# A change to a kernel

A Trainium2 kernel in raw Bass. Each change is traced through the code before it is run; then its result is given, and at the end why.

## The inputs

From the reference program:

~~~python
D_MODEL = 1024
BATCH = 1
SEQ = 512
DEPTH = 2
GRID_W = 64
CTX_LEN = 256
N_MIXERS = 2
D_FF = 4 * D_MODEL
N_MOD = 6
NORM_EPS = 1e-6
MLA_HEADS = 8
MLA_NOPE = 128
MLA_ROPE = 64
MLA_V = 128
MLA_Q_RANK = 384
MLA_KV_RANK = 256
ROPE_BASE = 10000.0
Q_BLOCK = 128
GLA_HEADS = 4
GLA_DK = D_MODEL // 2 // GLA_HEADS
GLA_DV = D_MODEL // GLA_HEADS
GLA_GATE_RANK = 16
GLA_TAU = 16.0
GLA_CHUNK = 64
N_MIXERS_2 = 4
DN_ALPHA = (2.0 * DEPTH) ** 0.25
DN_BETA = (8.0 * DEPTH) ** -0.25
LN_EPS = 1e-5
GDN_HEADS = 8
GDN_DK = D_MODEL // GDN_HEADS
GDN_DV = D_MODEL // GDN_HEADS
GDN_CONV = 4
GDN_CHUNK = 64
RET_HEADS = 4
RET_DK = D_MODEL // RET_HEADS
RET_DV = 2 * D_MODEL // RET_HEADS
RET_CHUNK = 128
RET_ROPE_BASE = 10000.0
GMLP_CHUNK = 128
GMLP_WIDTH = 2 * D_MODEL
GMLP_GROUPS = 8
SB_HEADS = 16
SB_DH = D_MODEL // SB_HEADS
SB_BLOCK = 128
FFN_HIDDEN = ((8 * D_MODEL // 3 + 255) // 256) * 256
FFN_CONV = 3
F32 = jnp.float32
_drawn_inputs = setup_inputs
def setup_inputs(seed=0):
    out = dict(first_inputs(seed))
    for name, value in second_inputs(seed + 1).items():
        if name != "x":
            out[name + "_2"] = value
    return out
def setup_inputs(seed=0):
    import zlib
    import numpy as np
    out = dict(_drawn_inputs(seed))
    spreads = {}
    factors = {'mla_g_q': 8.0,
     'mla_g_kv': 5.35,
     'gla_b_gate': 3.069,
     'gla_g_o': 51.139,
     'cond_b_2': 34.928,
     'ada_b_2': 4.539,
     'ffn_conv_b_2': 8.0,
     'gdn_norm_w_2': 21.352}
    for name, (base, spread) in spreads.items():
        noise = np.random.default_rng([zlib.crc32(name.encode()), seed]).standard_normal(out[name].shape)
        drawn = base * np.exp(spread * noise) if base else spread * noise
        out[name] = jnp.asarray(drawn.astype(out[name].dtype))
    for name, factor in factors.items():
        out[name] = (out[name] * factor).astype(out[name].dtype)
    return out
~~~

## The kernel

This version passes the check below. Parts that the changes do not touch are left out, as marked.

~~~python
import numpy as np
import concourse.bass as bass
from concourse import mybir
from contextlib import ExitStack
ACT = mybir.ActivationFunctionType
ALU = mybir.AluOpType
F32 = mybir.dt.float32
U32 = mybir.dt.uint32
XY = mybir.AxisListType.XY
P = 128
D = 1024
DB = D // P
CTX, SEQ = 256, 512
T = CTX + SEQ
HALF = T // 2
FF = 4096
FFB = FF // P
HID = 2816
HIDB = HID // P
MLA_H, NOPE, ROPE, Q_RANK, KV_RANK = 8, 128, 64, 384, 256
GLA_H, GLA_DV, GATE_RANK = 4, 256, 16
GDN_H = 8
RET_H, RET_DV = 4, 512
ALPHA = (2.0 * 2) ** 0.25
QT, KT = T // P, T // P
LT = SEQ // P
LEVELS = [1, 2, 4, 8, 16, 32, 64]
VEC = {}
# ... lines 29 to 40 left out
VEC_TILES = _rows // P
STAGES = [
# ... lines 43 to 49 left out
    ("ret_head", 4, 4, 12), ("ret_out", 1, 4, 8),
    ("ffn1_up", 11, 2, 2), ("ffn1_down", 4, 2, 2),
]
GROUP0, UNIT0, GROUPS, UNITS = {}, {}, {}, {}
_g = _u = 0
for _s, _n, _gi, _ui in STAGES:
    GROUP0[_s], UNIT0[_s], GROUPS[_s], UNITS[_s] = _g, _u, _gi, _ui
    _g, _u = _g + _n * _gi, _u + _n * _ui
    assert _gi % 2 == 0 and _ui % 2 == 0
MOD_W = 256
MOD_Q = DB // 2
MOD_CHUNKS = 6 * D // MOD_W
MOD_IT, MOD_UNIT = MOD_CHUNKS // 4, MOD_CHUNKS // 8
MOD_AT = 512 - 96
NORMS = {}
_b = 0
for _k, (_s, _n) in enumerate([
    ("h0", 8), ("cq", 3), ("ckv", 2), ("y0", 8), ("h0m", 8), ("y0m", 8),
    ("h1", 8), ("y1", 8), ("h1m", 8), ("y1m", 8),
    ("ln0", 8), ("ln0f", 8), ("ln1", 8), ("ln1f", 8),
]):
    NORMS[_s] = (_k, _b, _n)
    _b += _n
class Steps:
    def __init__(self, eng, sem):
        self.eng, self.sem, self.n, self.it, self.per, self.local = eng, sem, 0, None, 0, 0
    def did(self, ins):
        ins.then_inc(self.sem, 1)
        if self.it is None:
            self.n += 1
        else:
            self.local += 1
    def settle(self):
        v = self.n if self.it is None else self.it * self.per + (self.n + self.local)
        self.eng.wait_ge(self.sem, v)
    def enter(self, it, per):
        self.it, self.per, self.local = it, per, 0
    def leave(self, iterations):
        assert self.local == self.per, (self.local, self.per)
        self.n, self.it = self.n + iterations * self.per, None
def first_and_second_block(nc, A, out):
    ctx = ExitStack()
    with ctx:
        def sb(name, shape, dt=F32):
            return ctx.enter_context(nc.sbuf_tensor(name, shape, dt))
        def sem(name):
            return ctx.enter_context(nc.semaphore(name))
# ... lines 97 to 100 left out
        base_tab = sb("base_tab", [P, 2 * P])
        ident, ones = base_tab[:, 0:P], base_tab[:, P:2 * P]
        tab = sb("tab", [P, 2048])
        cols = sb("cols", [P, VEC_TILES, P])
        cs = sb("cs", [P, DB, 3])
# ... lines 106 to 108 left out
        sq = sb("sq", [P, 2, T])
        rstd = sb("rstd", [P, T])
        gate1 = sb("gate1", [P, DB, 2, GATE_RANK])
        gate2 = sb("gate2", [GATE_RANK, 2, P])
# ... lines 113 to 116 left out
        acc = ctx.enter_context(nc.psum_tensor("acc", [P, 2, 2, 512], F32))
        sc = ctx.enter_context(nc.psum_tensor("sc", [P, 2, 2, 512], F32))
        at = [0]
        def carve(*shape):
            n = int(np.prod(shape))
            a = arena[:, at[0]:at[0] + n]
            at[0] += n
            assert at[0] <= FFB * T, at[0]
            if len(shape) == 1:
                return a
            names = " ".join(f"a{i}" for i in range(len(shape)))
            return a.rearrange(f"p ({names}) -> p {names}", **{f"a{i}": s for i, s in enumerate(shape)})
# ... lines 129 to 203 left out
        r_raw = carve(2, 2, SEQ)
        r_sqr = r_raw.rearrange("p a b n -> p (a b) n")
        r_tmp = carve(2, SEQ)
        r_rot = carve(2, 2, SEQ)
        r_v = carve(LT, RET_DV)
        r_gate = carve(4, SEQ)
        r_s = carve(LT, SEQ)
        r_o = carve(4, SEQ)
        r_out = carve(16, SEQ)
        mod_w = tab[:, 0:1024].rearrange("p (s k n) -> p s k n", s=2, k=2)
        mod_acc = tab[:, 1024:2048].rearrange("p (s v n) -> p s v n", s=2, v=2)
        mod_psum = sc[:, 1, 1, :]
        rot2, dup, rotdup = tab[:, 0:P], tab[0:64, P:2 * P], tab[0:64, 2 * P:3 * P]
        rcos, rsin = tab[:, 384:384 + SEQ], tab[:, 896:896 + SEQ]
        keep64, tri_fb = tab[:, 0:T], tab[:, T:T + 2 * P]
        lvl_mask = [tab[:, l * P:(l + 1) * P] for l in range(7)]
        causal, last_row, keep128 = tab[:, 896:1024], tab[:, 1024:1152], tab[:, 1152:1664]
        const_in = sem("const_in")
        x_in = sem("x_in")
        gate1_in, ab_in = sem("gate1_in"), sem("ab_in")
# ... lines 224 to 226 left out
        w_loaded = [sem(f"w_loaded{s}") for s in range(2)]
        w_used = sem("w_used")
        acc_ready = sem("acc_ready")
        acc_free = [sem(f"acc_free{s}") for s in range(2)]
        dve_step, act_step = sem("dve_step"), sem("act_step")
        vec_turned, cols_ready = sem("vec_turned"), sem("cols_ready")
        x_turned, x_moved = sem("x_turned"), sem("x_moved")
        c_ready, e_ready = sem("c_ready"), sem("e_ready")
        ada_done, mod_ready = sem("ada_done"), sem("mod_ready")
        mod_loaded = [sem(f"mod_loaded{s}") for s in range(2)]
        mod_used = [sem(f"mod_used{s}") for s in range(2)]
        mod_summed = sem("mod_summed")
        x_ready = sem("x_ready")
        n_sq, n_used = sem("n_sq"), sem("n_used")
        n_std = sem("n_std")
        n_mul, h_ready = sem("n_mul"), sem("h_ready")
        n_mean, n_cent = sem("n_mean"), sem("n_cent")
        lat_ready, krope_ready = sem("lat_ready"), sem("krope_ready")
        qrope_ready, s_ready = sem("qrope_ready"), sem("s_ready")
        p_max, p_exp, p_ready = sem("p_max"), sem("p_exp"), sem("p_ready")
# ... lines 247 to 258 left out
        def unit(stage, j):
            return acc[:, (UNIT0[stage] + j) % 2]
        def flat(a):
            return a.rearrange("p a n -> p (a n)")
        def halves(a):
            return a.rearrange("p (h n) -> p h n", h=2)
        def chunks(a):
            return a.rearrange("p e (c n) -> p (e c) n", n=P)
        def loaded(eng, stage, it, j):
            g = GROUP0[stage] + j
            eng.wait_ge(w_loaded[g % 2], 16 * (g // 2 + 1) + it * (8 * GROUPS[stage]))
            return g % 2
        def finished(eng, stage, it, j):
            eng.wait_ge(acc_ready, UNIT0[stage] + j + 1 + it * UNITS[stage])
        def emptied(eng, stage, it, j):
            u = UNIT0[stage] + j
            eng.wait_ge(acc_free[u % 2], u // 2 + 1 + it * (UNITS[stage] // 2))
        def claim(eng, stage, it, j):
            u = UNIT0[stage] + j
            if u >= 2:
                eng.wait_ge(acc_free[u % 2], u // 2 + it * (UNITS[stage] // 2))
        def free(ins, stage, j):
            ins.then_inc(acc_free[(UNIT0[stage] + j) % 2], 1)
        def col(name, i):
            t, r, _ = VEC[name]
            return cols[:, t, r + i:r + i + 1]
        def vec(name, i, n):
            t, r, _ = VEC[name]
            return cols[:, t, r + i:r + i + n]
        def dyncol(name, i):
            t, r, _ = VEC[name]
            return cols[:, t, bass.ds(i + r, 1)]
        def piece(phase, it, i, q, by=1):
            return by * ((MOD_CHUNKS * phase + i) * (MOD_Q // 2) + q // 2 + 1) + it * (by * MOD_IT * MOD_Q // 2)
        rows = lambda a: a.rearrange("(r p) -> r p", p=P)
        rows2 = lambda a: a.rearrange("l (r p) -> (l r) p", p=P)
        rows3 = lambda a: a.rearrange("l i (r p) -> (l i r) p", p=P)
        vec_sources = [
            ("ada_b", rows2(A["ada_b"])), ("c", rows2(A["c"])), ("c_ctx", rows(A["c_ctx"])), ("c_2", rows2(A["c_2"])),
            ("cond_b", rows(A["cond_b_2"])), ("ada_b_2", rows2(A["ada_b_2"])), ("ln_g_2", rows3(A["ln_g_2"])),
            ("norm_g", rows3(A["norm_g"])), ("ln_b_2", rows3(A["ln_b_2"])), ("mla_g_q", rows2(A["mla_g_q"])),
            ("mla_g_kv", rows2(A["mla_g_kv"])), ("gla_b_gate", rows3(A["gla_b_gate"])), ("gla_g_o", rows2(A["gla_g_o"])),
            ("gdn_norm_w", rows(A["gdn_norm_w_2"])), ("conv_w0", rows2(A["ffn_conv_w_2"][0])),
            ("conv_b", rows2(A["ffn_conv_b_2"])), ("conv_w1", rows2(A["ffn_conv_w_2"][1])),
            ("gdn_conv_w", rows2(A["gdn_conv_w_2"])),
        ]
        consts = 16 * (1 + len(vec_sources))
        vec_rows = [max(VEC[n][1] + VEC[n][2] for n, _ in vec_sources if VEC[n][0] == t) for t in range(VEC_TILES)]
        block = ctx.enter_context(nc.Block())
        @block.sync
        def _(sp):
            def slot_free(stage, it, j):
                g = GROUP0[stage] + j
                if g >= 2:
                    sp.wait_ge(w_used, g + it * GROUPS[stage])
                return g % 2
            def load(stage, it, j, src, k, n):
                s = slot_free(stage, it, j)
                dst = wring[s][:, 0:k * n].rearrange("p (k n) -> p k n", k=k)
                sp.dma_start(dst, src).then_inc(w_loaded[s], 16)
            def blocks(w):
                return w.rearrange("(k p) n -> p k n", p=P)
            aw = [blocks(A["ada_w" if l < 2 else "ada_w_2"][l % 2]) for l in range(4)]
            for j in range(4):
                load("ada", 0, j, aw[0][:, :, j * 512:(j + 1) * 512], DB, 512)
            def in_columns(stage, w, n, k):
                wv, its = blocks(w), w.shape[1] // n // 2
                if dict((s, i) for s, i, _, _ in STAGES)[stage] == 1:
                    for j in range(2 * its):
                        load(stage, 0, j, wv[:, :, j * n:(j + 1) * n], k, n)
                    return
                with sp.Fori(0, its) as it:
                    for j in range(2):
                        load(stage, it, j, wv[:, :, bass.ds(it * (2 * n) + j * n, n)], k, n)
            def down(stage, w, k, phase=None):
                wv = blocks(w)
                with sp.Fori(0, 4) as it:
                    for j in range(2):
                        load(stage, it, j, wv[:, :, bass.ds(it * (2 * P) + j * P, P)], k, P)
                        if phase is None:
                            continue
                        for i in range(j * MOD_UNIT, (j + 1) * MOD_UNIT):
                            for q in range(MOD_Q):
                                sp.wait_ge(mod_used[q % 2], piece(phase, it, i, q))
                                sp.dma_start(mod_w[:, q % 2], aw[phase + 1][:, 2 * q:2 * q + 2, bass.ds(
                                    it * (MOD_IT * MOD_W) + i * MOD_W, MOD_W)]).then_inc(mod_loaded[q % 2], 16)
            load("mla_in", 0, 0, blocks(A["mla_w_dq"][0]), DB, Q_RANK)
            load("mla_in", 0, 1, blocks(A["mla_w_dkv"][0]), DB, KV_RANK + ROPE)
            cw = blocks(A["cond_w_2"])
            uq, ukv = blocks(A["mla_w_uq"][0]), blocks(A["mla_w_ukv"][0])
            with sp.Fori(0, MLA_H // 2) as it:
                load("mla_pair", it, 0, uq[:, :, bass.ds(it * 384, 384)], 3, 384)
                load("mla_pair", it, 1, ukv[:, :, bass.ds(it * 512, 512)], 2, 512)
                for j in range(2):
                    load("mla_pair", it, 2 + j, aw[0][:, :, bass.ds(it * 1024 + 2 * D + j * 512, 512)], DB, 512)
                for j in range(2):
                    load("mla_pair", it, 4 + j, cw[:, :, bass.ds(it * 256 + j * P, P)], DB, P)
# ... lines 356 to 359 left out
            w2 = A["gla_w_gate2"][0].rearrange("d r n -> r d n")
            with sp.Fori(0, GLA_H) as it:
                sp.wait_ge(acc_ready, UNIT0["gla_head"] - UNITS["gla_head"] + 8 + it * UNITS["gla_head"])
                sp.dma_start(gate2[:, :, :], w2[:, :, bass.ds(it * P, P)]).then_inc(gate2_in, 16)
                load("gla_head", it, 0, gq[:, :, bass.ds(it * P, P)], DB, P)
                load("gla_head", it, 1, gk[:, :, bass.ds(it * P, P)], DB, P)
# ... lines 366 to 368 left out
            in_columns("mlp1_up", A["mlp_w1"][1], 512, DB)
            sp.wait_ge(g_done, GLA_H + 1)
            down("mlp1_down", A["mlp_w2"][1], FFB, 1)
            gi = blocks(A["gdn_w_in_2"])
            with sp.Fori(0, GDN_H // 2) as it:
                for j in range(4):
                    load("gdn_pair", it, j, gi[:, :, bass.ds(it * 256 + j * D, 256)], DB, 256)
            in_columns("gdn_out", A["gdn_w_out_2"], 512, DB)
            def ffn(i):
                up = blocks(A["ffn_up_2"][i])
                with sp.Fori(0, HIDB // 2) as it:
                    for j in range(2):
                        load(f"ffn{i}_up", it, j, up[:, :, bass.ds(it * 256 + j * HID, 256)], DB, 256)
                if i == 0:
                    sp.wait_ge(d_done, GDN_H // 2 + 1)
                down(f"ffn{i}_down", A["ffn_down_2"][i], HIDB, 2 if i == 0 else None)
            ffn(0)
            ri = blocks(A["ret_w_in_2"])
            with sp.Fori(0, RET_H) as it:
                load("ret_head", it, 0, ri[:, :, bass.ds(it * 256, 256)], DB, 256)
                load("ret_head", it, 1, ri[:, :, bass.ds(it * 256 + D, 256)], DB, 256)
# ... lines 390 to 395 left out
            for t in range(LT):
                sp.wait_ge(o_moved, t + 1)
                sp.dma_start(out[0, t * P:(t + 1) * P, :], o_tok[:, t, :]).then_inc(out_done, 16)
            sp.wait_ge(out_done, 16 * LT)
        @block.tensor
        def _(pe):
            def group(stage, it, j, k, n):
                s = loaded(pe, stage, it, j)
                begun[0] = True
                return wring[s][:, 0:k * n].rearrange("p (k n) -> p k n", k=k)
            begun = [False]
            def mm(o, lhsT, rhs, start, stop):
                ins = pe.matmul(o, lhsT, rhs, start=start, stop=stop)
                if begun[0]:
                    ins.then_inc(w_used, 1)
                    begun[0] = False
                return ins
            def linear(u, w, m, x, n, nk, rows=P, at=0):
                for k in range(nk):
                    if n == T:
                        for h in range(2):
                            last = mm(u[at:at + rows, h, 0:HALF], w[:, k, m:m + rows],
                                      x(k)[:, h * HALF:(h + 1) * HALF], k == 0, k == nk - 1)
                    else:
                        last = mm(u[at:at + rows, 0, 0:n], w[:, k, m:m + rows], x(k), k == 0, k == nk - 1)
                return last
            def square_sum(name, n):
                _, b0, nb = NORMS[name]
                for b in range(nb):
                    pe.wait_ge(n_sq, b0 + b + 1)
                    s = sq[:, (b0 + b) % 2]
                    if n == T:
                        for h in range(2):
                            last = pe.matmul(sc[:, 0, h, 0:HALF], ones, s[:, h * HALF:(h + 1) * HALF],
                                             start=b == 0, stop=b == nb - 1)
                    else:
                        last = pe.matmul(sc[:, 0, 0, 0:n], ones, s[:, 0:n], start=b == 0, stop=b == nb - 1)
                    last.then_inc(n_used, 1)
            def mean_sum(stage):
                for b in range(DB):
                    emptied(pe, stage, *divmod(b, UNITS[stage]))
                    last = pe.matmul(sc[:, 0, 1, :], ones, xT[:, b, CTX:T], start=b == 0, stop=b == DB - 1)
                last.then_inc(n_mean, 1)
            seq_h = lambda k: hT[:, k, CTX:T]
# ... lines 440 to 455 left out
            def modulation(w, m, o, x):
                for k in range(DB):
                    last = mm(o, w[:, k, m * P:(m + 1) * P], x(k), k == 0, k == DB - 1)
                return last
            for j in range(4):
                w = group("ada", 0, j, DB, 512)
                for m in range(4):
                    c = MOD_AT + (4 * j + m) * 2
                    last = modulation(w, m, mod_psum[:, c:c + 2], lambda k: cs[:, k, 0:2])
            last.then_inc(ada_done, 1)
            def mod_sum(phase, it, i, nv):
                pe.wait_ge(mod_used[1], piece(phase, it, i, MOD_Q - 1) + 1)
                for b in range(MOD_W // P):
                    for v in range(nv):
                        c = MOD_AT + (i * (MOD_W // P) + b) * nv + v
                        for s in (v,) if nv == 2 else (0, 1):
                            last = pe.matmul(mod_psum[:, bass.ds(it * (MOD_IT * MOD_W // P * nv) + c, 1)],
                                             mod_acc[:, i % 2, s, b * P:(b + 1) * P], ones[:, 0:1],
                                             start=nv == 2 or s == 0, stop=nv == 2 or s == 1)
                last.then_inc(mod_summed, 1)
            def down(stage, n, h, nk, phase=None, nv=1):
                with pe.Fori(0, 4) as it:
                    for j in range(2):
                        w = group(stage, it, j, nk, P)
                        claim(pe, stage, it, j)
                        for k in range(nk):
                            if n == T:
                                for s in range(2):
                                    last = mm(unit(stage, j)[:, s, 0:HALF], w[:, k, :], h(k)[:, s * HALF:(s + 1) * HALF],
                                              k == 0, k == nk - 1)
                            else:
                                last = mm(unit(stage, j)[:, 0, 0:n], w[:, k, :], h(k), k == 0, k == nk - 1)
                            if phase is not None and (k + 1) % (nk // MOD_UNIT) == 0 and k + 1 < nk:
                                i = (k + 1) // (nk // MOD_UNIT) - 1
                                mod_sum(phase, it, j * MOD_UNIT + i, nv)
                        last.then_inc(acc_ready, 1)
            pe.wait_ge(h_ready, 8)
            w = group("mla_in", 0, 0, DB, Q_RANK)
            for j in range(6):
                if j == 3:
                    w = group("mla_in", 0, 1, DB, KV_RANK + ROPE)
                claim(pe, "mla_in", 0, j)
                linear(unit("mla_in", j), w, (j % 3) * P, all_h, T, DB,
                       rows=P if j < 5 else ROPE).then_inc(acc_ready, 1)
# ... lines 500 to 513 left out
            S = "mla_pair"
            columns = [None]
            with pe.Fori(0, MLA_H // 2) as it:
# ... lines 517 to 542 left out
                def scores(n):
                    e, t = n // QT, n % QT
                    spans = [(0, 0, CTX)] if t < 2 else [(h, h * HALF, HALF) for h in range(2)]
                    for h, k0, w in spans:
                        pe.matmul(sc[:, n % 2, h, 0:w], qn[:, e, t * P:(t + 1) * P], kn[:, e, k0:k0 + w],
                                  start=True, stop=False)
                        last = pe.matmul(sc[:, n % 2, h, 0:w], qr[:, t * P:(t + 1) * P], krope[:, e, k0:k0 + w],
                                         start=False, stop=True)
                    last.then_inc(s_ready, 1)
# ... lines 552 to 574 left out
                for n in range(2 * QT):
                    if n + 1 < 2 * QT:
                        scores(n + 1)
                    weigh(n)
            def out_proj(stage, x, n, nk, per):
                for j in range(8):
                    if j % per == 0:
                        w = group(stage, 0, j // per, nk, per * P)
                    claim(pe, stage, 0, j)
                    linear(unit(stage, j), w, (j % per) * P, x, n, nk).then_inc(acc_ready, 1)
            emptied(pe, "mla_pair", 3, 33)
            out_proj("mla_out", lambda k: attn[:, k, :], T, DB, 4)
            def mlp(i, n, x, h):
                up = f"mlp{i}_up"
                with pe.Fori(0, 4) as it:
                    for j in range(8):
                        if j % 4 == 0:
                            w = group(up, it, j // 4, DB, 512)
                        claim(pe, up, it, j)
                        linear(unit(up, j), w, (j % 4) * P, x, n, DB).then_inc(acc_ready, 1)
                pe.wait_ge(relu_free, 32 * (i + 1) + 2)
                if i == 0:
                    pe.wait_ge(mod_ready, 2)
                    pe.wait_ge(e_ready, 1)
                down(f"mlp{i}_down", n, h, FFB, i, 2 - i)
# ... lines 600 to 612 left out
            S = "gla_head"
# ... lines 614 to 709 left out
            S = "gdn_pair"
# ... lines 711 to 736 left out
                def products(j, left, right, wait=None):
                    claim(pe, S, it, j)
                    for e, c in tiles:
                        t = slice(c * P, (c + 1) * P)
                        last = pe.matmul(unit(S, j)[:, e, t], left[:, e, t], right[:, e, t], start=True, stop=True)
                    last.then_inc(acc_ready, 1)
# ... lines 743 to 799 left out
            def ffn(i):
                up = f"ffn{i}_up"
                with pe.Fori(0, HIDB // 2) as it:
                    for j in range(2):
                        w = group(up, it, j, DB, 256)
                        claim(pe, up, it, j)
                        for b in range(2):
                            for k in range(DB):
                                last = mm(unit(up, j)[:, b, :], w[:, k, b * P:(b + 1) * P], seq_h(k), k == 0, k == DB - 1)
                        last.then_inc(acc_ready, 1)
                emptied(pe, up, HIDB // 2 - 1, 1)
                down(f"ffn{i}_down", SEQ, lambda k: hid2[:, k, :], HIDB, 2 if i == 0 else None)
# ... lines 812 to 818 left out
            S = "ret_head"
# ... lines 820 to 890 left out
        def _(act):
            st = Steps(act, act_step)
            f = act.activation
            def squares(name, src, n, ready=None):
                _, b0, nb = NORMS[name]
                for b in range(nb):
                    if ready is not None:
                        ready(b)
                    if b0 + b >= 2:
                        act.wait_ge(n_used, b0 + b - 1)
                    f(sq[:, (b0 + b) % 2, 0:n], src(b), ACT.Square).then_inc(n_sq, 1)
            def deviation(name, n, width, e=0):
                k, b0, nb = NORMS[name]
                act.wait_ge(n_used, b0 + nb)
                i, o = (sc[:, 0, :, 0:HALF], halves(rstd)) if n == T else (sc[:, 0, 0, 0:n], rstd[:, 0:n])
                f(o, i, ACT.Sqrt, scale=1.0 / width, bias=eps[:, e:e + 1]).then_inc(n_std, 1)
            def affine(l, q, n, mul0):
                for b in range(DB):
                    act.wait_ge(n_mul, mul0 + b + 1)
                    if n == T:
                        f(hT[:, b, 0:CTX], hT[:, b, 0:CTX], ACT.Identity, scale=dcol[:, l, q, b, 1:2],
                          bias=mod[:, l, 24 * (q // 2) + b, 1:2])
                    f(hT[:, b, CTX:T], hT[:, b, CTX:T], ACT.Identity, scale=dcol[:, l, q, b, 0:1],
                      bias=mod[:, l, 24 * (q // 2) + b, 0:1]).then_inc(h_ready, 1)
            def modulate(l, q, x0):
                for b in range(DB):
                    act.wait_ge(x_ready, x0 + b + 1)
                    f(hT[:, b, CTX:T], xT[:, b, CTX:T], ACT.Identity, scale=dcol[:, l, q, b, 0:1],
                      bias=mod[:, l, 24 * (q // 2) + b, 0:1]).then_inc(h_ready, 1)
            def layer_norm_out(l, i, mul0):
                for b in range(DB):
                    act.wait_ge(n_mul, mul0 + b + 1)
                    f(xT[:, b, CTX:T], xT[:, b, CTX:T], ACT.Identity, scale=col("ln_g_2", (2 * l + i) * DB + b),
                      bias=col("ln_b_2", (2 * l + i) * DB + b)).then_inc(x_ready, 1)
            def x_at(b0, seq=False):
                return lambda b: act.wait_ge(x_ready, b0 + b + 1)
            def y_at(stage):
                return lambda b: emptied(act, stage, *divmod(b, UNITS[stage]))
            def const(dst, src, s):
                act.dma_start(dst, src).then_inc(s, 16)
# ... lines 931 to 969 left out
            def mlp(i, n):
                up = f"mlp{i}_up"
                with act.Fori(0, 4) as it:
                    for j in range(8):
                        finished(act, up, it, j)
                        act.wait_ge(relu_free, it * 8 + (32 * i + j + 1))
                        u = unit(up, j)
                        if n == T:
                            ins = f(halves(relu[:, j % 2, :]), u[:, :, 0:HALF], ACT.Relu)
                        else:
                            ins = f(relu[:, j % 2, 0:n], u[:, 0, 0:n], ACT.Relu)
                        free(ins, up, j)
# ... lines 982 to 988 left out
            x_seq = lambda b: xT[:, b, CTX:T]
            squares("y0", y_all, T, y_at("mla_out"))
            deviation("y0", T, D)
            squares("h0m", x_all, T, x_at(0))
            deviation("h0m", T, D)
            act.wait_ge(mod_ready, 2)
            affine(0, 2, T, 8)
            mlp(0, T)
            squares("y0m", y_all, T, y_at("mlp0_down"))
            deviation("y0m", T, D)
            act.wait_ge(mod_summed, 2 + MOD_CHUNKS)
            const(tab[:, 0:1024], A["tab_gla"], tab_in)
            squares("h1", x_all, T, x_at(8))
            deviation("h1", T, D)
            act.wait_ge(mod_ready, 3)
            affine(1, 0, T, 16)
            S = "gla_head"
            with act.Fori(0, GLA_H) as it:
                st.enter(it, 4)
                finished(act, S, it, 0)
                free(f(g_q, unit(S, 0)[:, 0, :], ACT.Copy, scale=P ** -0.5), S, 0)
# ... lines 1010 to 1032 left out
                finished(act, S, it, 17)
                free(f(rstd[:, 0:SEQ], unit(S, 17)[:, 0, :], ACT.Sqrt, scale=1.0 / GLA_DV, bias=eps[:, 0:1]), S, 17)
            st.leave(GLA_H)
            squares("y1", y_seq, SEQ, y_at("gla_out"))
            deviation("y1", SEQ, D)
            squares("h1m", x_seq, SEQ, x_at(16))
            deviation("h1m", SEQ, D)
            affine(1, 2, SEQ, 24)
            mlp(1, SEQ)
            squares("y1m", y_seq, SEQ, y_at("mlp1_down"))
            deviation("y1m", SEQ, D)
            act.wait_ge(mod_summed, 2 + 2 * MOD_CHUNKS)
            const(tab[:, 0:1664], A["tab_gdn"], tab_in)
            act.wait_ge(mod_ready, 4)
            modulate(2, 0, 24)
            act.wait_ge(ab_in, 48)
            f(a_dt[:, 2:3], a_dt[:, 0:1], ACT.Exp).then_inc(d_ga, 1)
            finished(act, "gdn_gate", 0, 1)
            free(f(d_row[:, 0, :], unit("gdn_gate", 1)[0:GDN_H, 0, :], ACT.Sigmoid), "gdn_gate", 1)
            emptied(act, "gdn_gate", 0, 0)
            st.did(f(sq[0:GDN_H, 0, 0:SEQ], rstd[0:GDN_H, 0:SEQ], ACT.Abs))
            st.settle()
            st.did(f(sq[0:GDN_H, 0, 0:SEQ], sq[0:GDN_H, 0, 0:SEQ], ACT.Exp, scale=-1.0))
# ... lines 1056 to 1061 left out
            S = "gdn_pair"
# ... lines 1063 to 1101 left out
            def layer_norm(stage, name, l, i, x0, mul0):
                squares(name, x_seq, SEQ, lambda b: act.wait_ge(n_cent, x0 - 32 + b + 1))
                deviation(name, SEQ, D, 1)
                layer_norm_out(l, i, mul0)
            def ffn(i):
                up = f"ffn{i}_up"
                with act.Fori(0, HIDB // 2) as it:
                    finished(act, up, it, 0)
                    act.wait_ge(f_conv, it * 1 + (HIDB // 2 * i + i + 1))
                    free(f(gpad[:, :, 2:SEQ + 2], unit(up, 0), ACT.Copy), up, 0)
                    act.wait_ge(f_conv, it * 1 + (HIDB // 2 * i + i + 2))
                    f(gsilu, gconv, ACT.Silu).then_inc(f_silu, 1)
# ... lines 1114 to 1120 left out
            S = "ret_head"
# ... lines 1122 to 1143 left out
        def _(dve):
            st = Steps(dve, dve_step)
            tt, ts, stt, cp = dve.tensor_tensor, dve.tensor_scalar, dve.scalar_tensor_tensor, dve.tensor_copy
            MUL, ADD, SUB, MIN, MAX = ALU.mult, ALU.add, ALU.subtract, ALU.min, ALU.max
            def reciprocal_of(name, n):
                k, _, _ = NORMS[name]
                dve.wait_ge(n_std, k + 1)
                st.did(dve.reciprocal(rstd[:, 0:n], rstd[:, 0:n]))
                st.settle()
            def normed(name, n):
                reciprocal_of(name, n)
                for b in range(DB):
                    tt(hT[:, b, T - n:T], xT[:, b, T - n:T], rstd[:, 0:n], MUL).then_inc(n_mul, 1)
            def residual(name, n, l, q):
                reciprocal_of(name, n)
                for b in range(DB):
                    st.did(tt(hT[:, b, T - n:T], hT[:, b, T - n:T], rstd[:, 0:n], MUL))
                st.settle()
                for b in range(DB):
                    if n == T:
                        stt(xT[:, b, 0:CTX], hT[:, b, 0:CTX], dcol[:, l, q, b, 1:2], xT[:, b, 0:CTX], MUL, ADD)
                    stt(xT[:, b, CTX:T], hT[:, b, CTX:T], dcol[:, l, q, b, 0:1], xT[:, b, CTX:T],
                        MUL, ADD).then_inc(x_ready, 1)
# ... lines 1167 to 1173 left out
            dve.wait_ge(cols_ready, 1)
            def modulation(l, i0, i1, nv, src=None):
                if src is None:
                    src = mod_psum[:, MOD_AT:MOD_AT + 48 * nv].rearrange("p (i v) -> p i v", v=nv)
                o = src[:, i0 * DB:i1 * DB]
                for v in range(nv):
                    b = vec("ada_b" if l < 2 else "ada_b_2", 48 * (l % 2) + i0 * DB, (i1 - i0) * DB)
                    st.did(tt(mod[:, l, i0 * DB:i1 * DB, v], o[:, :, v], b, ADD))
                st.settle()
                for q, (m, plus) in enumerate(((1, 1.0), (2, 0.0), (4, 1.0), (5, 0.0))):
                    if not i0 <= m < i1:
                        continue
                    for v in range(nv):
                        src = mod[:, l, m * DB:(m + 1) * DB, v]
                        if l < 2:
                            last = stt(dcol[:, l, q, :, v], src, plus, vec("norm_g", (4 * l + q) * DB, DB), ADD, MUL)
                        else:
                            last = ts(dcol[:, l, q, :, v], src, 1.0, 1.0 if plus else 1.0 / ALPHA, ADD, MUL)
                last.then_inc(mod_ready, 1)
            def mod_chunk(phase, it, i, vs):
                two = len(vs) == 2
                dve.wait_ge(mod_summed, MOD_CHUNKS * phase + i + 1 + it * MOD_IT)
                for q in range(MOD_Q):
                    s = q % 2
                    dve.wait_ge(mod_loaded[s], piece(phase, it, i, q, 16))
                    for kk in range(2):
                        k = 2 * q + kk
                        for j, v in enumerate(vs):
                            a, w = mod_acc[:, i % 2, j if two else kk, :], mod_w[:, s, kk, :]
                            if k == 0 or k == 1 and not two:
                                ins = ts(a, w, cs[:, k, v:v + 1], None, MUL)
                            else:
                                ins = stt(a, w, cs[:, k, v:v + 1], a, MUL, ADD)
                            if kk == 1 and j == len(vs) - 1:
                                ins.then_inc(mod_used[s], 1)
                            elif two and j == 1:
                                st.did(ins)
                        if two and kk == 0:
                            st.settle()
                    dve.wait_ge(mod_used[s], piece(phase, it, i, q) + 1)
            normed("h0", T)
            dve.memset(krope[:, :, :], 0.0).then_inc(krope_ready, 1)
            dve.wait_ge(krope_ready, 1)
            dve.wait_ge(ada_done, 1)
            modulation(0, 0, 2, 2)
            for j in range(5):
                finished(dve, "mla_in", 0, j)
                free(cp(halves(cq[:, j, :] if j < 3 else ckv[:, j - 3, :]), unit("mla_in", j)[:, :, 0:HALF]), "mla_in", j)
            finished(dve, "mla_in", 0, 5)
# ... lines 1223 to 1236 left out
            for name, x, nb, g in (("cq", cq, 3, "mla_g_q"), ("ckv", ckv, 2, "mla_g_kv")):
                reciprocal_of(name, T)
                for b in range(nb):
                    stt(x[:, b, :], x[:, b, :], col(g, b), rstd[:, :], MUL, MUL).then_inc(lat_ready, 1)
            S = "mla_pair"
            scale = (NOPE + ROPE) ** -0.5
            with dve.Fori(0, MLA_H // 2) as it:
                st.enter(it, 1 + 12 * 2)
                for j, o in ((0, qn[:, 0]), (1, qn[:, 1]), (2, qraw), (3, kn[:, 0]), (4, kn[:, 1])):
                    finished(dve, S, it, j)
# ... lines 1247 to 1261 left out
                for n in range(2 * QT + 1):
# ... lines 1263 to 1269 left out
                    if n:
                        nk = 2 if (n - 1) % QT < 2 else KT
                        u = 10 + 2 * (n - 1)
                        finished(dve, S, it, u)
                        free(cp(probT[:, (n - 1) % 2, 0:nk * P], flat(unit(S, u))[:, 0:nk * P]), S, u)
                    if n < 2 * QT:
                        w = CTX if t < 2 else T
# ... lines 1277 to 1280 left out
                    if n:
                        m, u = n - 1, 11 + 2 * (n - 1)
                        finished(dve, S, it, u)
                        if m < 8:
                            cp(mod[:, 0, bass.ds(it * 8 + (2 * DB + m), 1), :], unit(S, u)[:, 1:2, 0:2])
                        elif m < 10:
                            cp(cs[:, bass.ds(it * 2 + (m - 8), 1), 2:3], unit(S, u)[:, 1:2, 0:1])
                        free(cp(attn[:, bass.ds(it * 2 + m // QT, 1), (m % QT) * P:(m % QT) * P + P],
                                unit(S, u)[:, 0:1, 0:P]), S, u)
            st.leave(MLA_H // 2)
            emptied(dve, S, MLA_H // 2 - 1, 33)
            modulation(0, 2, 6, 2, mod[:, 0])
            dve.wait_ge(mod_ready, 2)
            for s in range(2):
                dve.memset(mod_w[:, s, 0, 0:1], 0.0).then_inc(mod_used[s], 1)
                dve.memset(mod_acc[:, s, 0, 0:1], 0.0).then_inc(mod_summed, 1)
            def out_y(stage, n):
                for j in range(8):
                    finished(dve, stage, 0, j)
                    if n == T:
                        ins = cp(halves(hT[:, j, :]), unit(stage, j)[:, :, 0:HALF])
                    else:
                        ins = cp(hT[:, j, CTX:T], unit(stage, j)[:, 0, :])
                    free(ins, stage, j)
            def mlp(i, n):
                up, down = f"mlp{i}_up", f"mlp{i}_down"
                with dve.Fori(0, 4) as it:
                    for j in range(8):
                        emptied(dve, up, it, j)
                        r = relu[:, j % 2:j % 2 + 1, 0:n]
                        tt(hid[:, bass.ds(it * 8 + j, 1), 0:n], r, r, MUL).then_inc(relu_free, 1)
                dve.wait_ge(e_ready, 1)
                with dve.Fori(0, 4) as it:
                    st.enter(it, MOD_IT * MOD_Q if i == 0 else 0)
                    for j in range(2):
                        for c in range(j * MOD_UNIT, (j + 1) * MOD_UNIT):
                            mod_chunk(i, it, c, ((0, 1), (2,))[i])
                        finished(dve, down, it, j)
                        if n == T:
                            ins = cp(hT[:, bass.ds(it * 2 + j, 1), :].rearrange("p a (h n) -> p (a h) n", h=2),
                                     unit(down, j)[:, :, 0:HALF])
                        else:
                            ins = cp(hT[:, bass.ds(it * 2 + j, 1), CTX:T], unit(down, j)[:, 0:1, :])
                        free(ins, down, j)
                st.leave(4)
                dve.wait_ge(mod_summed, 2 + MOD_CHUNKS * (i + 1))
                modulation(i + 1, 0, 6, 2 - i)
                dve.wait_ge(mod_ready, 3 + i)
# ... lines 1329 to 1340 left out
            S = "gla_head"
            c64 = lambda a: a.rearrange("p (c n) -> p c n", n=64)
            with dve.Fori(0, GLA_H) as it:
                st.enter(it, 19)
                for j in range(3):
                    finished(dve, S, it, 2 + j)
# ... lines 1347 to 1428 left out
            dve.wait_ge(tab_in, 48)
            dve.tensor_tensor_scan(d_row[:, 1, :], keep128[0:GDN_H, :], rstd[0:GDN_H, 0:SEQ], 0.0, MUL, ADD).then_inc(d_rows, 1)
            emptied(dve, "gdn_gate", 0, 1)
            dve.memset(d_S[:, :, :], 0.0).then_inc(d_rows, 1)
# ... lines 1433 to 1447 left out
            S = "gdn_pair"
# ... lines 1449 to 1497 left out
                def level_mask(l):
                    tt(chunks(d_Lm[:, l % 2]), chunks(d_LT), c8(lvl_mask[l]), MUL).then_inc(d_lm, 1)
# ... lines 1500 to 1554 left out
                tt(d_out[:, bass.ds(it * 2, 2), :], d_o, d_z, MUL).then_inc(d_done, 1)
            st.leave(GDN_H // 2)
            def add_residual(stage, l, q, loop, phase=None):
                if not loop:
                    for j in range(8):
                        finished(dve, stage, 0, j)
                        free(stt(xT[:, j, CTX:T], unit(stage, j)[:, 0, :], dcol[:, l, q, j, 0:1], xT[:, j, CTX:T], MUL, ADD), stage, j)
                    return
                with dve.Fori(0, 4) as it:
                    st.enter(it, 0)
                    for j in range(2):
                        if phase:
                            for c in range(j * MOD_UNIT, (j + 1) * MOD_UNIT):
                                mod_chunk(phase, it, c, (2,))
                        finished(dve, stage, it, j)
                        x = xT[:, bass.ds(it * 2 + j, 1), CTX:T]
                        free(stt(x, unit(stage, j)[:, 0:1, :], dcol[:, l, q, bass.ds(it * 2 + j, 1), 0], x, MUL, ADD), stage, j)
                st.leave(4)
                if phase:
                    dve.wait_ge(mod_summed, 2 + MOD_CHUNKS * (phase + 1))
                    modulation(phase + 1, 0, 6, 1)
                    dve.wait_ge(mod_ready, 3 + phase)
            def layer_norm(name, i):
                dve.wait_ge(n_mean, i + 1)
                for b in range(DB):
                    stt(xT[:, b, CTX:T], sc[:, 0, 1, :], -1.0 / D, xT[:, b, CTX:T], MUL, ADD).then_inc(n_cent, 1)
                reciprocal_of(name, SEQ)
                for b in range(DB):
                    tt(xT[:, b, CTX:T], xT[:, b, CTX:T], rstd[:, 0:SEQ], MUL).then_inc(n_mul, 1)
            def ffn(i):
                up = f"ffn{i}_up"
                dve.memset(gpad[:, :, 0:2], 0.0).then_inc(f_conv, 1)
                with dve.Fori(0, HIDB // 2) as it:
                    st.enter(it, 2 * 2)
                    emptied(dve, up, it, 0)
                    for tap in (2, 0, 1):
                        for b in range(2):
# ... lines 1592 to 1595 left out
                            else:
                                ins = stt(gconv[:, b, :], s, w, gconv[:, b, :], MUL, ADD)
                            if tap == 1 and b == 1:
                                ins.then_inc(f_conv, 1)
                            elif tap == 1:
                                pass
                            else:
# ... lines 1603 to 1617 left out
            S = "ret_head"
# ... lines 1619 to 1692 left out
    last = np.zeros((P, P), f)
# ... lines 1694 to 1705 left out
INPUTS = ["x", "c", "ctx", "c_ctx", "ada_w", "ada_b", "norm_g", "mlp_w1", "mlp_w2", "mla_w_dq", "mla_g_q", "mla_w_uq",
# ... lines 1707 to 1710 left out
def kernel(**inputs):
# ... lines 1712 to 1719 left out
    for name, a in given.items():
        arrays[f"in_{name}"] = a
        A[name] = nc.dram_tensor(f"in_{name}", a.shape, _mybir.dt.from_np(a.dtype), kind="ExternalInput").ap()
    out = nc.dram_tensor("out_0", (1, SEQ, D), _mybir.dt.float32, kind="ExternalOutput").ap()
# ... lines 1724 to 1727 left out
~~~

## The check

Each version is built for the chip and then run in the instruction-level simulator with its race detector on. The run must end, and the outputs must be finite and agree with the reference within bounds. A version can fail by a data race, a semaphore race, a deadlock, NaN or inf, wrong values, a read of memory that it has not written, or a refusal by the build. The simulator fills memory that was never written with NaN and refuses most reads of bytes that still belong to an earlier tile.

## Change 1, to the kernel above

~~~diff
--- before.py
+++ after.py
@@ -56,9 +56,9 @@
     GROUP0[_s], UNIT0[_s], GROUPS[_s], UNITS[_s] = _g, _u, _gi, _ui
     _g, _u = _g + _n * _gi, _u + _n * _ui
     assert _gi % 2 == 0 and _ui % 2 == 0
-MOD_W = 256
-MOD_Q = DB // 2
-MOD_CHUNKS = 6 * D // MOD_W
+MOD_SLOTS, MOD_Q = 4, 2
+MOD_K = DB // MOD_Q
+MOD_CHUNKS = 6 * DB
 MOD_IT, MOD_UNIT = MOD_CHUNKS // 4, MOD_CHUNKS // 8
 MOD_AT = 512 - 96
 NORMS = {}
@@ -210,8 +210,9 @@
         r_s = carve(LT, SEQ)
         r_o = carve(4, SEQ)
         r_out = carve(16, SEQ)
-        mod_w = tab[:, 0:1024].rearrange("p (s k n) -> p s k n", s=2, k=2)
-        mod_acc = tab[:, 1024:2048].rearrange("p (s v n) -> p s v n", s=2, v=2)
+        mod_w = [a.rearrange("p (k n) -> p k n", k=MOD_K)
+                 for a in (tab[:, 0:512], tab[:, 512:1024], tab[:, 1024:1536], rstd[:, 0:512])]
+        mod_acc = tab[:, 1536:2048].rearrange("p (s v n) -> p s v n", s=2, v=2)
         mod_psum = sc[:, 1, 1, :]
         rot2, dup, rotdup = tab[:, 0:P], tab[0:64, P:2 * P], tab[0:64, 2 * P:3 * P]
         rcos, rsin = tab[:, 384:384 + SEQ], tab[:, 896:896 + SEQ]
@@ -233,8 +234,8 @@
         x_turned, x_moved = sem("x_turned"), sem("x_moved")
         c_ready, e_ready = sem("c_ready"), sem("e_ready")
         ada_done, mod_ready = sem("ada_done"), sem("mod_ready")
-        mod_loaded = [sem(f"mod_loaded{s}") for s in range(2)]
-        mod_used = [sem(f"mod_used{s}") for s in range(2)]
+        mod_loaded = [sem(f"mod_loaded{s}") for s in range(MOD_SLOTS)]
+        mod_used = [sem(f"mod_used{s}") for s in range(MOD_SLOTS)]
         mod_summed = sem("mod_summed")
         x_ready = sem("x_ready")
         n_sq, n_used = sem("n_sq"), sem("n_used")
@@ -288,8 +289,11 @@
         def dyncol(name, i):
             t, r, _ = VEC[name]
             return cols[:, t, bass.ds(i + r, 1)]
-        def piece(phase, it, i, q, by=1):
-            return by * ((MOD_CHUNKS * phase + i) * (MOD_Q // 2) + q // 2 + 1) + it * (by * MOD_IT * MOD_Q // 2)
+        def mod_slot(i, q):
+            return (MOD_Q * i + q) % MOD_SLOTS
+        def piece(phase, it, i, by=1):
+            a = MOD_SLOTS // MOD_Q
+            return by * ((MOD_CHUNKS * phase + i) // a + 1) + it * (by * MOD_IT // a)
         rows = lambda a: a.rearrange("(r p) -> r p", p=P)
         rows2 = lambda a: a.rearrange("l (r p) -> (l r) p", p=P)
         rows3 = lambda a: a.rearrange("l i (r p) -> (l i r) p", p=P)
@@ -332,6 +336,8 @@
                         load(stage, it, j, wv[:, :, bass.ds(it * (2 * n) + j * n, n)], k, n)
             def down(stage, w, k, phase=None):
                 wv = blocks(w)
+                if phase is not None:
+                    sp.wait_ge(n_mul, (16, 32, 40)[phase])
                 with sp.Fori(0, 4) as it:
                     for j in range(2):
                         load(stage, it, j, wv[:, :, bass.ds(it * (2 * P) + j * P, P)], k, P)
@@ -339,9 +345,10 @@
                             continue
                         for i in range(j * MOD_UNIT, (j + 1) * MOD_UNIT):
                             for q in range(MOD_Q):
-                                sp.wait_ge(mod_used[q % 2], piece(phase, it, i, q))
-                                sp.dma_start(mod_w[:, q % 2], aw[phase + 1][:, 2 * q:2 * q + 2, bass.ds(
-                                    it * (MOD_IT * MOD_W) + i * MOD_W, MOD_W)]).then_inc(mod_loaded[q % 2], 16)
+                                s = mod_slot(i, q)
+                                sp.wait_ge(mod_used[s], piece(phase, it, i))
+                                sp.dma_start(mod_w[s], aw[phase + 1][:, MOD_K * q:MOD_K * (q + 1), bass.ds(
+                                    it * (MOD_IT * P) + i * P, P)]).then_inc(mod_loaded[s], 16)
             load("mla_in", 0, 0, blocks(A["mla_w_dq"][0]), DB, Q_RANK)
             load("mla_in", 0, 1, blocks(A["mla_w_dkv"][0]), DB, KV_RANK + ROPE)
             cw = blocks(A["cond_w_2"])
@@ -464,14 +471,12 @@
                     last = modulation(w, m, mod_psum[:, c:c + 2], lambda k: cs[:, k, 0:2])
             last.then_inc(ada_done, 1)
             def mod_sum(phase, it, i, nv):
-                pe.wait_ge(mod_used[1], piece(phase, it, i, MOD_Q - 1) + 1)
-                for b in range(MOD_W // P):
-                    for v in range(nv):
-                        c = MOD_AT + (i * (MOD_W // P) + b) * nv + v
-                        for s in (v,) if nv == 2 else (0, 1):
-                            last = pe.matmul(mod_psum[:, bass.ds(it * (MOD_IT * MOD_W // P * nv) + c, 1)],
-                                             mod_acc[:, i % 2, s, b * P:(b + 1) * P], ones[:, 0:1],
-                                             start=nv == 2 or s == 0, stop=nv == 2 or s == 1)
+                pe.wait_ge(mod_used[mod_slot(i, MOD_Q - 1)], piece(phase, it, i) + 1)
+                for v in range(nv):
+                    for s in (v,) if nv == 2 else (0, 1):
+                        last = pe.matmul(mod_psum[:, bass.ds(it * (MOD_IT * nv) + (MOD_AT + i * nv + v), 1)],
+                                         mod_acc[:, i % 2, s, :], ones[:, 0:1],
+                                         start=nv == 2 or s == 0, stop=nv == 2 or s == 1)
                 last.then_inc(mod_summed, 1)
             def down(stage, n, h, nk, phase=None, nv=1):
                 with pe.Fori(0, 4) as it:
@@ -995,8 +1000,8 @@
             affine(0, 2, T, 8)
             mlp(0, T)
             squares("y0m", y_all, T, y_at("mlp0_down"))
+            act.wait_ge(mod_summed, 2 + MOD_CHUNKS)
             deviation("y0m", T, D)
-            act.wait_ge(mod_summed, 2 + MOD_CHUNKS)
             const(tab[:, 0:1024], A["tab_gla"], tab_in)
             squares("h1", x_all, T, x_at(8))
             deviation("h1", T, D)
@@ -1040,8 +1045,8 @@
             affine(1, 2, SEQ, 24)
             mlp(1, SEQ)
             squares("y1m", y_seq, SEQ, y_at("mlp1_down"))
+            act.wait_ge(mod_summed, 2 + 2 * MOD_CHUNKS)
             deviation("y1m", SEQ, D)
-            act.wait_ge(mod_summed, 2 + 2 * MOD_CHUNKS)
             const(tab[:, 0:1664], A["tab_gdn"], tab_in)
             act.wait_ge(mod_ready, 4)
             modulate(2, 0, 24)
@@ -1194,23 +1199,22 @@
                 two = len(vs) == 2
                 dve.wait_ge(mod_summed, MOD_CHUNKS * phase + i + 1 + it * MOD_IT)
                 for q in range(MOD_Q):
-                    s = q % 2
-                    dve.wait_ge(mod_loaded[s], piece(phase, it, i, q, 16))
-                    for kk in range(2):
-                        k = 2 * q + kk
+                    s = mod_slot(i, q)
+                    dve.wait_ge(mod_loaded[s], piece(phase, it, i, 16))
+                    for kk in range(MOD_K):
                         for j, v in enumerate(vs):
-                            a, w = mod_acc[:, i % 2, j if two else kk, :], mod_w[:, s, kk, :]
+                            k = MOD_K * q + kk
+                            a, w = mod_acc[:, i % 2, j if two else kk % 2, :], mod_w[s][:, kk, :]
                             if k == 0 or k == 1 and not two:
                                 ins = ts(a, w, cs[:, k, v:v + 1], None, MUL)
                             else:
                                 ins = stt(a, w, cs[:, k, v:v + 1], a, MUL, ADD)
-                            if kk == 1 and j == len(vs) - 1:
-                                ins.then_inc(mod_used[s], 1)
-                            elif two and j == 1:
-                                st.did(ins)
-                        if two and kk == 0:
+                        if kk == MOD_K - 1:
+                            ins.then_inc(mod_used[s], 1)
+                            dve.wait_ge(mod_used[s], piece(phase, it, i) + 1)
+                        elif two or kk % 2:
+                            st.did(ins)
                             st.settle()
-                    dve.wait_ge(mod_used[s], piece(phase, it, i, q) + 1)
             normed("h0", T)
             dve.memset(krope[:, :, :], 0.0).then_inc(krope_ready, 1)
             dve.wait_ge(krope_ready, 1)
@@ -1291,8 +1295,9 @@
             emptied(dve, S, MLA_H // 2 - 1, 33)
             modulation(0, 2, 6, 2, mod[:, 0])
             dve.wait_ge(mod_ready, 2)
+            for s in range(MOD_SLOTS):
+                dve.memset(mod_w[s % 3][:, s // 3, 0:1], 0.0).then_inc(mod_used[s], 1)
             for s in range(2):
-                dve.memset(mod_w[:, s, 0, 0:1], 0.0).then_inc(mod_used[s], 1)
                 dve.memset(mod_acc[:, s, 0, 0:1], 0.0).then_inc(mod_summed, 1)
             def out_y(stage, n):
                 for j in range(8):
@@ -1311,7 +1316,7 @@
                         tt(hid[:, bass.ds(it * 8 + j, 1), 0:n], r, r, MUL).then_inc(relu_free, 1)
                 dve.wait_ge(e_ready, 1)
                 with dve.Fori(0, 4) as it:
-                    st.enter(it, MOD_IT * MOD_Q if i == 0 else 0)
+                    st.enter(it, MOD_IT * MOD_Q * (3, 1)[i])
                     for j in range(2):
                         for c in range(j * MOD_UNIT, (j + 1) * MOD_UNIT):
                             mod_chunk(i, it, c, ((0, 1), (2,))[i])
@@ -1561,7 +1566,7 @@
                         free(stt(xT[:, j, CTX:T], unit(stage, j)[:, 0, :], dcol[:, l, q, j, 0:1], xT[:, j, CTX:T], MUL, ADD), stage, j)
                     return
                 with dve.Fori(0, 4) as it:
-                    st.enter(it, 0)
+                    st.enter(it, MOD_IT * MOD_Q if phase else 0)
                     for j in range(2):
                         if phase:
                             for c in range(j * MOD_UNIT, (j + 1) * MOD_UNIT):
~~~

### Trace

1. Hunks in order.
- Constants: MOD_SLOTS=4, MOD_Q=2, MOD_K=4, MOD_CHUNKS=48, so MOD_IT=12 and MOD_UNIT=6 (were 24, 6, 3).
- `mod_w` becomes four [P,4,128] slots: tab 0:512, 512:1024, 1024:1536 and `rstd[:, 0:512]`. `mod_acc` becomes tab 1536:2048, [2,2,128].
- `mod_loaded` and `mod_used` become four semaphores each.
- New `mod_slot(i,q)=(2i+q)%4`; `piece` becomes by*((48*phase+i)//2+1)+it*6*by.
- SP `down`: new `wait_ge(n_mul, (16,32,40)[phase])`; DMAs go to slot s.
- PE `mod_sum`: waits on `mod_used[mod_slot(i,1)]` and writes one column per v.
- ACT: the `mod_summed` wait moves before `deviation` for y0m and y1m.
- DVE `mod_chunk`: new inner loop and steps; priming memsets; `st.enter` counts in `mlp` and `add_residual`.

2. Shapes and columns. The DMA source is `aw[..][:, 4q:4q+4, ds(it*1536+i*128,128)]`, [P,4,128], matching a slot. The last trip, it=3 and i=11, ends at 4608+1408+128=6144=6*D. PSUM column for nv=2: it*24+416+2i+v, at most 72+416+22+1=511. For nv=1 it is at most 36+416+11=463. `modulation` reads `MOD_AT + 48*nv` as (i v), which is the same layout.

3. Slot counts. Even i uses slots 0,1 and odd i uses slots 2,3. The priming gives each `mod_used[s]` the value 1; the fourth memset writes `mod_w[0][:,1,0:1]`, not rstd. Phase 0, it=0: piece is 1 for i=0,1 and 2 for i=2,3. SP's wait of 1 is met by priming; DVE waits `mod_loaded` ≥16, then increments `mod_used` to 2 and waits on 2. At it=3, i=11, piece is 5+1+18=24, and `mod_used[3]` ends at 25. Phase 1 starts at 48//2+1=25, which is continuous. Is the priming write at slot 0 ordered against the first DMA into slot 0? That DMA waits `mod_used[0]`≥1 only, while the memset of `mod_w[0][:,1,0]` increments `mod_used[3]`. The new `n_mul`≥16 wait on SP covers it: those increments come from later DVE instructions (`normed` for h0m), behind `st.settle()` waits in `residual`.

4. Step counts. For two=True: kk=0,1,2 each give `st.did`, so 3 per q and 12*2*3=72, matching `(3,1)[0]`. For two=False only kk=1 counts (kk=3 takes the first branch), so 12*2*1=24, matching `mlp` i=1 and `add_residual` with phase=2. Same-engine read-after-write for two=False: kk0 writes a0, kk1 writes a1 and settles, kk2 reads a0, kk3 reads a1 and waits `mod_used`. Each reuse lies behind a wait on the same or a later DVE instruction.

5. Does PE sum every chunk? The trigger in `down` is `(k + 1) % (nk // MOD_UNIT) == 0 and k + 1 < nk`. For mlp, nk=32 and 32//6=5: k+1 = 5,10,15,20,25,30 gives i=0..5, six sums, with 30<32. For ffn0, nk=HIDB=22 and 22//6=3: k+1 = 3,6,9,12,15,18,21, and 21<22 holds. That gives seven calls, i=0..6, where the passing code had 22//3=7 and k+1 = 7,14,21, three calls. Phase 2 therefore has one extra `mod_sum` per j.

6. Follow phase 2, it=0. `mod_summed` starts at 2+96=98. For j=0, PE sums chunks 0..5 and then chunk `0*6+6`=6 at k=20, before `last.then_inc(acc_ready, 1)` for unit j=0. Chunk 6 uses slots 0,1, and PE waits `mod_used[1]` ≥ (96+6)//2+1+1=53. After chunks 0,2,4 `mod_used[1]` stands at 49+3=52. The value 53 needs DVE's `mod_chunk(2,0,6)`. In `add_residual`, DVE runs `for c in range(j*MOD_UNIT,(j+1)*MOD_UNIT)` = 0..5, then `finished(dve, stage, it, j)`, which waits on `acc_ready` for unit 0; chunk 6 comes only in j=1, after that wait. PE increments `acc_ready` only after k=21, which is queued behind the wait for 53. PE waits on DVE and DVE waits on PE, on every schedule. The two calling lines, `down(f"ffn{i}_down", ..., HIDB, 2 if i == 0 else None)` on PE and SP, are printed; DVE's call to `add_residual` is left out, but the printed `phase` branch serves this stage.

7. Earlier phases must be checked for a fault that comes first. Slot 3 aliases rstd[:,0:512], written by DMA.
- Phase 0: `n_mul`≥16 means `normed` h0 (8) and h0m (8) have finished; ACT's `affine(0,2,T,8)` waits 9..16 on the same counts. The last rstd readers before the loop are those `tt` instructions, each carrying the increment. `deviation("h0m")` wrote rstd earlier, ordered by `n_std` and the reciprocal's settle.
- The next rstd write is `deviation("y0m")`, now behind `mod_summed` ≥ 50. That value follows PE's sum of chunk 47, which waits `mod_used[3]` ≥ 25, the last DVE read of slot 3. Closed by the moved wait.
- Phase 1: `affine(1,2,SEQ,24)` takes 25..32, so 32 marks the end of `normed` h1m. The gla writes of rstd precede it through the residual chain. `deviation("y1m")` waits 98.
- Phase 2: `layer_norm` for ln0 adds eight `n_mul`, giving 40. The ACT calls after it are left out and not judged.

8. Tab reuse. Slots 0..2 and `mod_acc` stay inside tab 0:2048, the range the passing code used for the same purpose. The DMA now also writes 1024:1536, formerly written by DVE only. In phase 0 the earlier DVE readers (rcos, rsin) precede the priming memsets, and the MLA PE reads precede `emptied(dve, S, 3, 33)`. In phase 1 SP has `wait_ge(g_done, GLA_H + 1)` and `n_mul`≥32, and tab_gla occupies only 0:1024. In phase 2 `d_done` and `n_mul`≥40 follow the GDN readers of `causal` and `keep128`. ACT's `const(tab...)` loads still follow the `mod_summed` waits.

9. `mod_acc` reuse. DVE's chunk i waits `mod_summed` ≥ 48*phase+i+1+12*it. With the priming of 2, this means sums through chunk i-2 are done, which was the last reader of `mod_acc[:, i%2]`. PE's wait on the q=1 slot follows the last DVE write of both accumulators.

10. Progress in phases 0 and 1. SP issues load j=0, twelve slot DMAs, then load j=1. The DMA for chunk 5 needs DVE's chunk 3, which needs PE's sum of chunk 1 at k=9 of j=0. Load j=1 needs `w_used` from the first matmul of j=0. DVE reaches `finished` after chunk 5, and PE sums chunk 5 at k=29, then increments `acc_ready`. No cycle forms. The `n_mul` wait on SP depends on norms that precede the up projections, whose loads were issued earlier.

11. Weighing. Phases 0 and 1 close on counts, aliasing and progress; the riskiest access there, the DMA into rstd, is bounded by the `n_mul` wait and the moved `mod_summed` waits. In phase 2, nk//MOD_UNIT=3 yields a seventh `mod_sum` that waits for a chunk DVE starts only after `acc_ready` for the same unit. This cycle is certain on every schedule at the first trip of ffn0_down. The extra call's column stays inside the bank (at most 36+416+12=464), so the build has no reason to refuse it. The forecast is a deadlock.

Verdict before the run: it deadlocks (chance of passing: 2 in 100).

### Result

The version deadlocked.

~~~text
DeadlockException: Deadlock detected!
simulate(): machine quiescent with 5 timeline(s) still parked — deadlock:
  Core 0: DVE waits for PE, PE waits for DVE.
  The program has branches, so an instruction said to be still to come may never run.
  Core 0: DVE is stuck at I-9754 (FusedRegOps, just before kernel.py:1576): acc_ready (Sem111) is 546 and must be >= 547. PE I-3987 (Matmult, kernel.py:415) would add 1, but comes 3 instructions after I-9579, where PE is stuck; 25 more instructions would add to it.
  Core 0: PE is stuck at I-9579 (FusedRegOps, just before kernel.py:477): mod_used1 (Sem129) is 52 and must be >= 53. DVE I-8736 (TensorScalarPtr, kernel.py:1211) adds 1 on each pass of its loop, and DVE is stuck in that loop at I-9754; 5 more instructions would add to it.
  Core 0: ACT is stuck at I-5560 (EventSemaphore, just before kernel.py:906): n_cent (Sem140) is 8 and must be >= 9. DVE I-9044 (TensorScalarPtr, kernel.py:1585) would add 1, but comes 96 instructions after I-9754, where DVE is stuck; 23 more instructions would add to it.
  Core 0: PL is stuck at I-9391 (EventSemaphore): barrier_Pool_Activation_PE_DVE_SP_gather (Sem96) is 0 and must be >= 4. SP I-9388 (Drain, just after kernel.py:405) would add 1, but comes 64 instructions after I-9494, where SP is stuck; 3 more instructions would add to it.
  Core 0: SP is stuck at I-9494 (FusedRegOps, just before kernel.py:350): mod_used0 (Sem128) is 52 and must be >= 53. DVE I-8723 (TensorScalarPtr, kernel.py:1211) adds 1 on each pass of its loop, and DVE is stuck in that loop at I-9754; 5 more instructions would add to it.
~~~

## Trying a fix

Step 6 found this. PE at `mod_used1` 52, needing 53, is the seventh `mod_sum`; DVE at `acc_ready` 546, needing 547, is `finished` for unit 0. The new `MOD_UNIT` makes 22//6=3. The trigger must stop after `MOD_UNIT` sums.

~~~diff
--- before.py
+++ after.py
@@ -491,5 +491,5 @@
                             else:
                                 last = mm(unit(stage, j)[:, 0, 0:n], w[:, k, :], h(k), k == 0, k == nk - 1)
-                            if phase is not None and (k + 1) % (nk // MOD_UNIT) == 0 and k + 1 < nk:
+                            if phase is not None and (k + 1) % (nk // MOD_UNIT) == 0 and (k + 1) // (nk // MOD_UNIT) <= MOD_UNIT:
                                 i = (k + 1) // (nk // MOD_UNIT) - 1
                                 mod_sum(phase, it, j * MOD_UNIT + i, nv)
~~~

With `nk` 22 the sums fall at k+1 = 3 to 18, exactly six; with 32 they stay at 5 to 30. Phase 2 then ends at `mod_summed` 146, and DVE can free the unit. The next `rstd` write waits for `n_cent`, behind that count. Phases 0 and 1 already ran. The remaining risk is a left-out reader or writer of `tab` or `rstd` around phase 2, or a wrong value the deadlock hid. Chance of passing: 89 in 100.

The patched version passed the check.

The run confirms that six `mod_sum` calls per unit end the wait cycle and that the outputs agree; the patched version was not run on a chip. The patch cures the fault, adds no wait and gives up no part of the change. The forecast's next `rstd` write behind `n_cent` rests on left-out calls of `layer_norm`, so that order is likely, not shown. The code shows no second trigger of this kind to mend.

## Why change 1 failed

The rule comes from the code: per unit `j`, PE may call `mod_sum` only for the `MOD_UNIT` chunks that DVE builds before `finished(dve, stage, it, j)`. In the kernel before the change, 22//3=7 gave three calls for three chunks, so `k + 1 < nk` never had to bound the count. A chip would hang too (not run): the cycle does not depend on timing, and the Trainium skill, "Debugging Trainium Hangs", lists unsatisfiable semaphore waits as a cause of hangs.

The trace in hindsight. Steps 5 and 6 decided it.

Step 8 is false in "formerly written by DVE only": ACT's DMA `const(tab[:, 0:1664], A["tab_gdn"], tab_in)` also wrote tab 1024:1536.

Steps 3, 7 and 8 rested partly on left-out lines: the calls of `normed`, `residual` and `layer_norm` behind the `n_mul` values 16, 32 and 40, and the readers of `tab`. Step 6 inferred DVE's left-out call of `add_residual`; DVE's wait on `acc_ready` agrees with it.

The trace named no second fault, and none showed. The patched version keeps the slot in `rstd`, so step 7's unjudged `rstd` write after phase 2 raises no race in the simulator; on a chip it is not run.

To carry over. When a change alters a chunk count such as `MOD_UNIT`, recount every unchanged trigger built on `nk // MOD_UNIT` for each `nk` that reaches it. Compare the waits it issues with what the producing engine delivers before any wait of its own that can be met only after those waits.
